# A change to a kernel

A Trainium2 kernel in Tile for eight cores. Each change is traced through the code before it is run; then its result is given, and at the end why.

## The inputs

From the reference program:

~~~python
D_MODEL = 1024
BATCH = 1
SEQ = 512
DEPTH = 1
CHUNK = 128
SGU_HEADS = 8
SGU_HEAD_DIM = D_MODEL // SGU_HEADS
SGU_WIDTH = SGU_HEADS * SGU_HEAD_DIM
POOL_WINDOWS = (2, 4, 8, 16)
POOL_GROUPS = len(POOL_WINDOWS)
POOL_WIDTH = D_MODEL
POOL_GROUP_DIM = POOL_WIDTH // POOL_GROUPS
N_BRANCHES = 2
SPLIT_SGU = 2 * SGU_WIDTH
SPLIT_POOL = SPLIT_SGU + POOL_WIDTH
IN_WIDTH = SPLIT_POOL + N_BRANCHES * D_MODEL
N_EXPERTS = 16
N_EXPERT_GROUPS = 4
EXPERTS_PER_GROUP = N_EXPERTS // N_EXPERT_GROUPS
TOP_K = 2
D_EXPERT = D_MODEL // 2
N_MOD = 6
EPS = 1e-6
kernel_name = 'hybrid_sgu_pool_grouped_moe_adaln'
_drawn_inputs = setup_float32
def setup_float32(seed: int = 0) -> dict:
    key = jax.random.key(0)
    ks = jax.random.split(key, 24)
    f32 = jnp.float32
    nrm = lambda k, shape, s: jax.random.normal(k, shape, f32) * s
    L, D = DEPTH, D_MODEL
    return {
        'x': nrm(ks[0], (BATCH, SEQ, D), 1.0),
        'c': nrm(ks[1], (BATCH, D), 1.0),
        'w_ada': nrm(ks[2], (L, D, N_MOD * D), 0.5 * D ** -0.5),
        'b_ada': nrm(ks[3], (L, N_MOD * D), 0.02),
        'norm_mix_g': 1.0 + nrm(ks[4], (L, D), 0.02),
        'w_in': nrm(ks[5], (L, D, IN_WIDTH), D ** -0.5),
        'v_norm_g': 1.0 + nrm(ks[6], (L, SGU_WIDTH), 0.02),
        'sgu_w': nrm(ks[7], (L, SGU_HEADS, CHUNK, CHUNK), CHUNK ** -0.5),
        'sgu_b': 1.0 + nrm(ks[8], (L, SGU_HEADS, CHUNK), 0.1),
        'pool_w': nrm(ks[9], (L, POOL_GROUPS, POOL_GROUP_DIM, POOL_GROUP_DIM), POOL_GROUP_DIM ** -0.5),
        'pool_scale': 1.0 + nrm(ks[10], (L, POOL_WIDTH), 0.1),
        'w_branch_a': nrm(ks[11], (L, SGU_WIDTH, D), SGU_WIDTH ** -0.5),
        'w_branch_b': nrm(ks[12], (L, POOL_WIDTH, D), POOL_WIDTH ** -0.5),
        'w_out': nrm(ks[13], (L, D, D), D ** -0.5),
        'norm_ffn_g': 1.0 + nrm(ks[14], (L, D), 0.02),
        'router_w': nrm(ks[15], (D, N_EXPERTS), D ** -0.5),
        'router_bias': nrm(ks[16], (N_EXPERTS,), 0.01),
        'w_exp_gate': nrm(ks[17], (L, N_EXPERTS, D, D_EXPERT), D ** -0.5),
        'w_exp_up': nrm(ks[18], (L, N_EXPERTS, D, D_EXPERT), D ** -0.5),
        'w_exp_down': nrm(ks[19], (L, N_EXPERTS, D_EXPERT, D), D_EXPERT ** -0.5),
        'final_norm_g': 1.0 + nrm(ks[20], (D,), 0.02),
    }
def setup_float32(seed=0):
    import zlib
    import numpy as np
    out = dict(_drawn_inputs(seed))
    spreads = {}
    factors = {'norm_mix_g': 6.159,
     'v_norm_g': 17.753,
     'final_norm_g': 8.116,
     'norm_ffn_g': 8.0,
     'router_bias': 4.248}
    for name, (base, spread) in spreads.items():
        noise = np.random.default_rng([zlib.crc32(name.encode()), seed]).standard_normal(out[name].shape)
        drawn = base * np.exp(spread * noise) if base else spread * noise
        out[name] = jnp.asarray(drawn.astype(out[name].dtype))
    for name, factor in factors.items():
        out[name] = (out[name] * factor).astype(out[name].dtype)
    return out
def setup_inputs():
    return {k: jnp.asarray(v).astype(jnp.bfloat16) for k, v in setup_float32(0).items()}
~~~

## The kernel

This version passes the check below. Parts that the changes do not touch are left out, as marked.

~~~python
import numpy as np
import ml_dtypes
from contextlib import ExitStack
import concourse.bass as bass
from concourse import mybir
AF = mybir.ActivationFunctionType
OP = mybir.AluOpType
AX = mybir.AxisListType
BF = mybir.dt.bfloat16
F32 = mybir.dt.float32
F16 = mybir.dt.float16
GROUP = [list(range(8))]
EPS = 1e-6
SYNC = mybir.DependencyInfo(mybir.DependencyClass.Sync, mybir.DependencyReason.DATA)
ALL = ("core_a", "core_b", "hbm")
# ... lines 16 to 23 stand in the diff
I32 = mybir.dt.int32
def input_shard_spec():
    return {
        "c": (None, ALL),
        "w_ada": (None, ALL, None),
        "norm_ffn_g": (None, ALL),
        "v_norm_g": (None, ALL),
        "sgu_w": (None, ALL, None, None),
# ... lines 32 to 43 left out
def _const_tables():
    bf = ml_dtypes.bfloat16
    i = np.arange(128)
    ident = np.eye(128, dtype=np.float32)
    causal_t = (i[:, None] <= i[None, :]).astype(np.float32)
    before = (i[:, None] < i[None, :]).astype(np.float32)
    ones = np.ones((128, 128), np.float32)
    mats = np.concatenate([ident, causal_t, before, ones], axis=1).astype(bf)
    band = np.zeros((4, 128, 4, 128), np.float32)
    for g, w in enumerate((2, 4, 8, 16)):
        d = i[None, :] - i[:, None]
        inside = ((d >= 0) & (d < w)).astype(np.float32)
        first = inside / np.minimum(i + 1, w)[None, :].astype(np.float32) - ident
        hi = first.astype(bf).astype(np.float32)
        band[g, :, 0] = hi
        band[g, :, 1] = first - hi
        band[g, :, 2] = inside / w - ident
        dp = d + 128
# ... lines 62 to 74 stand in the diff
    iota_x = np.ascontiguousarray(np.broadcast_to(beyond, (128, NX)).astype(np.float16)).view(bf)
    pi_x = np.ascontiguousarray(beyond.reshape(TX, 128).T).astype(np.float32)
    return np.ascontiguousarray(np.concatenate(bits, axis=1)).view(bf), band, iota_x, pi_x
def kernel(tc, ins, outs):
    nc = tc.nc
    V, S, T, G = nc.vector, nc.scalar, nc.tensor, nc.gpsimd
    out = outs[0]
# ... lines 82 to 87 left out
    sb = es.enter_context(tc.sbuf_pool(name="sb", bufs=1))
    wk = es.enter_context(tc.sbuf_pool(name="wk", bufs=2))
    dr = es.enter_context(tc.tile_pool(name="dr", bufs=1, space=bass.MemoryType.DRAM))
    pm = es.enter_context(tc.psum_pool(name="pm", bufs=8))
    def bank(shape=(128, 512), name="mm", dtype=F32):
        return pm.tile(list(shape), dtype, name=name, tag="mm")
    def after(dma, *insts):
        for i in insts:
            tc.add_manual_dep(dma.ins, i.ins.name, SYNC, reason="load order")
        return dma
    S.preload_act_table(AF.Gelu_apprx_tanh)
    cT = sb.tile([128, 1], BF, name="cT")
    nc.sync.dma_start(cT[:], ins["c"][0, :].rearrange("(p o) -> p o", o=1))
# ... lines 101 to 114 stand in the diff
    load_x(0)
    load_x(1)
    bmix = sb.tile([128, 2, 8], BF, name="bmix")
    nc.sync.dma_start(bmix[:], ins["b_ada"][0, 0:2048].rearrange("(m p j) -> p m j", m=2, j=8))
    gmix = sb.tile([128, 8], BF, name="gmix")
    nc.sync.dma_start(gmix[:], ins["norm_mix_g"][0, :].rearrange("(p j) -> p j", j=8))
    load_x(2)
# ... lines 122 to 124 left out
    tgrp = tpid // 2
    win_v = ins["w_in"][0, :, :].rearrange("(p j) e -> p j e", j=8)
    def win_tile(name, n):
        return sb.tile([128, 8, n], BF, name=name, tag=name)
    w_v, w_p, w_u, w_ga, w_gb = (
        win_tile(nm, n) for nm, n in (("w_v", 128), ("w_p", 128), ("w_u", 128), ("w_ga", 128), ("w_gb", 128))
    )
    hh8 = sb.tile([128, 8, 512], BF, name="hh8", tag="hh8")
    hl8 = sb.tile([128, 8, 512], F16, name="hl8", tag="hl8")
    hh = [hh8[:, j, :] for j in range(8)]
    hl = [hl8[:, j, :] for j in range(8)]
# ... lines 136 to 144 left out
    fgrow = sb.tile([128, 128], BF, name="fgrow")
    paced = []
    def load(dst, src, *deps, q=nc.sync):
        paced.append(after(q.dma_start(dst, src), *deps, *paced[-3:-2]))
    def load_win(t, col, *deps):
        load(t[:], win_v[:, :, bass.ds(col, t.shape[2])], *deps)
    def load_kp(t, name, *deps):
        load(t[:], ins[name][0, :, :].rearrange("(p j) e -> p j e", j=8), *deps)
    wgu, wd = {}, {}
    def load_gate_up(e, *deps, tag=None, q=nc.sync):
        if tag:
            t = sb.tile([128, 2, 8, 256], BF, name=f"wgu{e}", tag=tag)
        else:
            t = r_p[:].rearrange("p h r f -> p (h r f)")[:, e * 4096 : (e + 1) * 4096]
            t = t.rearrange("p (i j f) -> p i j f", i=2, j=8)
        for i, nm in enumerate(("w_exp_gate", "w_exp_up")):
            load(t[:, i], ins[nm][0, e, :, :].rearrange("(p j) f -> p j f", j=8), *deps, q=q)
        wgu[e] = t
    def load_down(es_, tag, q=nc.sync):
        t = sb.tile([128, len(es_), 2, 1024], BF, name=f"wd{es_[0]}", tag=tag)
        for n, e in enumerate(es_):
            load(t[:, n], ins["w_exp_down"][0, e, :, :].rearrange("(a p) d -> p a d", p=128), q=q)
            wd[e] = t[:, n]
    def loads_1(dep):
        for half in range(2):
            j = slice(4 * half, 4 * half + 4)
            load(w_v[:, j, :], win_v[:, j, bass.ds(pid * 128 + 1024, 128)], *([] if half else [dep]))
        load_win(w_p, pid * 128 + 2048)
        load_win(w_u, pid * 128)
        load_win(w_ga, pid * 128 + 3072)
        load(band[:], band_d[bass.ds(grp * 128, 128), :].rearrange("p (k q) -> p k q", k=4))
        nc.sync.dma_start(wpool[:], ins["pool_w"][0, 0, :, :].rearrange("(j p) e -> p j e", p=128))
        load(wada[:, 2048:4096], ins["w_ada"][0, :, 2048:4096])
        load(wada[:, 4096:6144], ins["w_ada"][0, :, 4096:6144])
        load(tab[:, 128:], tab_d[:, 128:])
    def loads_rms():
# ... lines 181 to 187 left out
        nc.sync.dma_start(
            rows5[1:5, :], ins["b_ada"][0, 2048:6144].rearrange("(m q) -> m q", m=4)[:, bass.ds(pid * 128, 128)]
# ... lines 190 to 196 left out
    def loads_3(dep):
        load_kp(wo, "w_out", dep)
        nc.sync.dma_start(fgrow[:], ins["final_norm_g"][:].partition_broadcast(128))
    r_mod = sb.tile([128, 8, 16], F32, name="r_mod")
    r_m2 = sb.tile([128, 8, 4], F32, name="r_m2")
    r_st = sb.tile([128, 8, 24], F32, name="r_st")
    r_ya = sb.tile([128, 2, 8, 512], BF, name="r_ya")
    r_yb = [sb.tile([128, 8, 512], BF, name=f"r_yb{i}") for i in range(2)]
    r_p = sb.tile([128, 2, 8, 512], BF, name="r_p")
    r_mg = [sb.tile([128, 8, 256], BF, name=f"r_mg{i}") for i in range(3)]
# ... lines 207 to 214 stand in the diff
        return 2 if len(t.shape) == 4 else 1
    class Exchange:
        def __init__(self, cc, tiles):
            self.cc, self.sem = cc, {}
            sems = list(cc.sems)
            for t in tiles:
                self.sem[id(t)] = [sems.pop() for _ in range(pieces(t))]
        def run(self, dst, src, **pattern):
            sem = self.sem[id(dst)].pop()
            if len(dst.shape) == 4:
                dst = dst[:, 1 - len(self.sem[id(dst)])]
            flat = dst[:].rearrange("p r f -> p (r f)") if "sizes" in pattern else dst[:]
            inc = self.cc.remote_dma_broadcast_einops(flat, src, remote_sem=sem, **pattern)
            self.cc.wait_inc(sem, inc, acquire=[dst[:]])
        def gather(self, dst, src):
            self.run(dst, src, repeat="R p f -> S p R f")
        def gather_pj(self, dst, src):
            self.run(dst, src, repeat="R (q j) f -> S (R q) (j f)", sizes={"j": 8})
        def alltoall(self, dst, src):
            self.run(dst, src, rearrange="R p (S d) -> S p R d")
        def alltoall_pj(self, dst, src):
            self.run(dst, src, rearrange="R (q j) (S f) -> S (R q) (j f)", sizes={"j": 8, "S": 8})
    arrive = [r_mod, r_m2, r_st, r_ya, *r_yb, r_p, *r_mg, r_mg3, r_sl, *r_rt, *r_x]
    E = mybir.EngineType
    es.enter_context(tc.manual_schedule(engines={E.PE, E.Activation, E.DVE, E.Pool, E.SP}))
    main = tc.collective(replica_groups=GROUP, shared_outs=[t[:] for t in arrive], sems=sum(map(pieces, arrive)))
# ... lines 241 to 246 stand in the diff
    G.memset(eps1[:], EPS)
    def rsqrt(dst, src, n):
        G.tensor_tensor(dst, src, mhalf[:, 0:n], OP.pow)
    def rsqrt_mean(dst, ssq, l):
        S.activation(l, ssq, AF.Ln, scale=1.0 / 1024, bias=eps1[:])
        S.activation(dst, l, AF.Exp, scale=-0.5)
    def lo16(ap):
# ... lines 254 to 257 left out
    S.activation(cth[:], cT[:], AF.Tanh, scale=0.5)
    cact = sb.tile([128, 1], F32, name="cact")
    V.scalar_tensor_tensor(cact[:], cth[:], 1.0, cT[:], OP.add, OP.mult)
# ... lines 261 to 263 left out
    def warm(n, *deps):
        ps = bank(name="warm") if n else None
        for i in range(n):
            mm = T.matmul(ps[:], wz[:, 0:128], wz[:, 128:640], start=True, stop=True)
            if i == 0:
                after(mm, *deps)
# ... lines 270 to 272 left out
    for ch in (0, 2):
        S.activation(junk[:], x[:, ch, :], AF.Square, accum_out=ssx[:, ch : ch + 1])
    warm(6)
    ps_md = bank((128, 16, 32), "ps_md")
    cact32 = cact2[:].unsqueeze(1).to_broadcast([128, 16, 2])
    for m in range(2):
        w = wada[:, m * 1024 : (m + 1) * 1024].rearrange("p (q j) -> p j q", j=8)
        for j in range(8):
            mm = T.matmul(ps_md[:, m * 8 + j, :], w[:, j, :], cact32, start=True, stop=True)
        if m == 0:
            after(load_x(3), mm)
            warm(1)
    mods = sb.tile([128, 16], F32, name="mods")
    got_mods = V.tensor_reduce(mods[:], ps_md[:, :, 0:2], axis=AX.X, op=OP.add)
    ex.gather(r_mod, mods[:])
    loads_1(got_mods)
    V.scalar_tensor_tensor(junk2[:], x[:, 1, :], 1.0, x[:, 1, :], OP.mult, OP.mult, accum_out=ssx[:, 1:2])
    xps = [bank((128, 2, 512), f"xps{i}", BF) for i in range(4)]
    for ch in range(4):
        warm((2, 0, 0, 0)[ch])
        for j in range(8):
            T.transpose(
                xps[j % 4][:, j // 4, ch * 128 : (ch + 1) * 128],
                x[:, ch, :].rearrange("t (p j) -> t j p", j=8)[:, j, :], ident,
            )
    mod1 = sb.tile([128, 16], F32, name="mod1")
    V.tensor_reduce(mod1[:], r_mod[:].rearrange("p r f -> p f r"), axis=AX.X, op=OP.add)
    V.tensor_tensor(mod1[:], mod1[:], bmix[:].rearrange("p m j -> p (m j)"), OP.add)
    amix = sb.tile([128, 8], F32, name="amix")
    V.scalar_tensor_tensor(amix[:], mod1[:, 8:16], 1.0, gmix[:], OP.add, OP.mult)
# ... lines 303 to 307 left out
    ps_v = bank(name="ps_v")
    vb = sb.tile([128, 128], F32, name="vb")
    ps_sc = bank((128, 4, 2), "ps_sc")
# ... lines 311 to 315 left out
    ps_vb = bank((128, 128), "ps_vb")
    rms_d = dr.tile([128, 4], F32, name="rms_d")
    def v_shift():
        shift_col(0, w_v)
        V.tensor_reduce(vcol[:], ps_sc[:, 0, :], axis=AX.X, op=OP.add)
        V.tensor_scalar(vdiag[:], ident, vcol[:], None, OP.mult)
    hk = {k: sb.tile([128, 512], F32, name=f"hk{k}", tag=t) for k, t in ((2, "f0"), (6, "f1"))}
    def h_in(k):
        ps = xps[k % 4][:, k // 4, :]
        if k in hk:
            S.activation(hk[k][:], ps, AF.Copy, scale=amix[:, k : k + 1])
            G.tensor_copy(hh[k], hk[k][:])
            n = 256 if k == 6 else 512
            G.tensor_tensor(hl[k][:, 0:n], hk[k][:, 0:n], hh[k][:, 0:n], OP.subtract)
        else:
            S.activation(hh[k], ps, AF.Copy, scale=amix[:, k : k + 1])
# ... lines 332 to 335 left out
    def v_in(ns):
        for n in ns:
            i, k = "hl".index(vseq[n][0]), int(vseq[n][1])
            for ch in range(4):
                c = slice(ch * 128, (ch + 1) * 128)
                T.matmul(
                    ps_v[:, c], (hh, hl)[i][k][:, c], w_v[:, k, :],
                    start=(n == 0 and ch == 0), stop=(n == 15), skip_group_check=True,
# ... lines 344 to 352 left out
    S.activation(junk[:], x[:, 3, :], AF.Square, accum_out=ssx[:, 3:4])
    S.activation(vb[:], ps_vb[:], AF.Copy)
    V.tensor_scalar(msx[:], ssx[:], 1.0 / 1024, EPS, OP.mult, OP.add)
# ... lines 356 to 362 left out
    for ch in range(4):
        V.scalar_tensor_tensor(
            vpre[:, ch, :], ps_v[:, ch * 128 : (ch + 1) * 128], rstdx[:, ch : ch + 1], vb[:], OP.mult, OP.add
        )
        if ch % 2:
            S.activation(vg[:, ch - 1 : ch + 1, :], vpre[:, ch - 1 : ch + 1, :], AF.Gelu_apprx_tanh)
    for ch in range(4):
        got_st = V.bn_stats(st[:, ch * 6 : ch * 6 + 6], vg[:, ch, :])
    ex.gather(r_st, st[:])
    pTh = sb.tile([128, 4, 128], BF, name="pTh")
    pTl = sb.tile([128, 4, 128], F16, name="pTl")
    def pool_in(ch):
        ps = bank((128, 128))
        for k in range(8):
            for i, h in enumerate((hh, hl)):
                T.matmul(
                    ps[:], h[k][:, ch * 128 : (ch + 1) * 128], w_p[:, k, :],
                    start=(k == 0 and i == 0), stop=(k == 7 and i == 1),
                )
        S.activation(pTh[:, ch, :], ps[:], AF.Copy, scale=rstdx[:, ch : ch + 1])
        V.scalar_tensor_tensor(pTl[:, ch, :], ps[:], rstdx[:, ch : ch + 1], pTh[:, ch, :], OP.mult, OP.subtract)
    def pool_window(hf):
        ps_q = bank((128, 256), "ps_q")
        for ch in (2 * hf, 2 * hf + 1):
# ... lines 387 to 390 left out
            for i, (l, b, n) in enumerate(seq):
                T.matmul(
                    o[:, 0:n], l, band[:, b, 0:n], start=(i == 0), stop=(i == len(seq) - 1), skip_group_check=True
# ... lines 394 to 399 left out
    for ch in range(3):
# ... lines 401 to 406 left out
    for ch in range(4):
# ... lines 408 to 412 left out
    def chan_major(w, ps=None, ks=range(8)):
        ps = ps or bank()
# ... lines 415 to 426 left out
    for ch in range(4):
# ... lines 428 to 435 left out
        ps = bank((128, 256))
# ... lines 437 to 457 left out
    for ch in range(4):
# ... lines 459 to 478 left out
    for ch in range(4):
# ... lines 480 to 521 left out
    shf, gf = mod[:, 1:2], mod[:, 3:4]
    gmh = sb.tile([128, 1], F32, name="gmh")
    V.tensor_scalar(gmh[:], mod[:, 0:1], 0.5, None, OP.mult)
    gp = sb.tile([128, 1], F32, name="gp")
    V.scalar_tensor_tensor(gp[:], mod[:, 2:3], 1.0, gffn, OP.add, OP.mult)
    rwg = sb.tile([128, 16], F32, name="rwg")
    V.tensor_scalar(rwg[:], rw[:], gp[:], None, OP.mult)
    shb = sb.tile([128, 128], F32, name="shb")
    V.tensor_scalar(shb[:], ones, shf, None, OP.mult)
    gfd = sb.tile([128, 128], BF, name="gfd")
    G.tensor_scalar(gfd[:], ident, gf, None, OP.mult)
    def gate(n, ps):
# ... lines 534 to 536 left out
        S.activation(t[:], pre[:], AF.Tanh, scale=0.5, bias=scol[:, n + 1 : n + 2])
        return t
    chan_major(w_ga, ps_ga, range(4, 8))
# ... lines 540 to 543 left out
    def branch_a(qt):
        c = slice(qt * 128, (qt + 1) * 128)
        ps_a = bank((128, 128))
        for k in range(8):
            for i in range(2):
                r = r_ya[:, qt // 2, k, i * 256 + (qt % 2) * 128 : i * 256 + (qt % 2) * 128 + 128]
                T.matmul(ps_a[:], wa[:, k, :], lo16(r) if i else r, start=(k == 0 and i == 0), stop=(k == 7 and i == 1))
        V.scalar_tensor_tensor(m2[:, c], ta[:, c], 1.0, ps_a[:], OP.add, OP.mult)
    def branch_b(t0, n):
        c = slice(t0, t0 + n)
        ps_b = bank((128, n))
        for k in range(8):
            for i in range(2):
                r = r_yb[t0 // 256][:, k, i * 256 + t0 % 256 : i * 256 + t0 % 256 + n]
                T.matmul(ps_b[:], wb[:, k, :], lo16(r) if i else r, start=(k == 0 and i == 0), stop=(k == 7 and i == 1))
        m1 = sb.tile([128, n], F32, name=f"m1_{t0}")
        V.scalar_tensor_tensor(m1[:], tb[:, c], 1.0, ps_b[:], OP.add, OP.mult)
        V.tensor_tensor(m1[:], m1[:], m2[:, c], OP.add)
        mg = sb.tile([128, 2 * n], BF, name=f"mg{t0}")
        S.activation(mg[:, 0:n], m1[:], AF.Copy)
        got_mg = V.tensor_tensor(lo16(mg[:, n : 2 * n]), m1[:], mg[:, 0:n], OP.subtract)
        ex.gather_pj(r_mg[t0 // 128] if n == 128 else r_mg3, mg[:])
# ... lines 566 to 572 left out
    for t0 in (384, 448):
        got_mg = branch_b(t0, 64)
    ps_sl = bank((128, 16), "ps_sl")
# ... lines 576 to 578 left out
    ex.gather(r_sl, slp[:])
    load_gate_up(0, got_mg)
# ... lines 581 to 584 left out
    ps_lg = bank((128, 3, 17), "ps_lg")
    def out_proj(t0, n):
        c = slice(t0, t0 + n)
        ps_o = bank((128, n))
        for k in range(8):
            for i in range(2):
                r = (r_mg[t0 // 128] if n == 128 else r_mg3[:, t0 % 128 // 64])[:, k, i * n : (i + 1) * n]
                T.matmul(ps_o[:], wo[:, k, :], lo16(r) if i else r, start=(k == 0 and i == 0), stop=(k == 7 and i == 1))
        V.scalar_tensor_tensor(x1[:, c], ps_o[:], gmh[:], xT[:, c], OP.mult, OP.add)
        S.activation(xsq[:].rearrange("p a b -> p (a b)")[:, c], x1[:, c], AF.Square)
    ps_l3 = bank((128, 17), "ps_l3")
    def partials(qt):
        xq = x1[:, qt * 128 : (qt + 1) * 128]
        lq = ps_l3 if qt == 3 else ps_lg[:, qt, :]
        T.matmul(lq[:, 0:16], xq, rwg[:], start=(qt % 3 == 0), stop=True, skip_group_check=True)
        T.matmul(lq[:, 16:17], xsq[:, qt, :], ones32[:, 0:1], start=False, stop=True, skip_group_check=True)
# ... lines 601 to 609 left out
    ex.gather(r_rt[0], rt[:, 0:3, :].rearrange("p c e -> p (c e)"))
    S.preload_act_table_set("natural_log_exp_and_others")
    partials(3)
    got_rt = V.tensor_copy(rt[:, 3, :], ps_l3[:])
    ps_x2 = [bank((128, 128), f"ps_x2{i}") for i in range(4)]
    for qt in range(4):
        T.matmul(ps_x2[qt][:], x1[:, qt * 128 : (qt + 1) * 128], ident32[:], start=True, stop=True)
    ex.gather(r_rt[1], rt[:, 3, :])
    V.tensor_reduce(shl[:], r_sl[:].rearrange("p r f -> p f r"), axis=AX.X, op=OP.add)
    load_gate_up(1, got_rt)
    load_gate_up(2, tag="hh8")
    R = sb.tile([128, 4, 17], F32, name="R")
    rv = [t[:].rearrange("p r (c e) -> p c e r", e=17) for t in r_rt]
    rc = (slice(0, 3), slice(3, 4))
    for i in range(2):
        V.tensor_reduce(R[:, rc[i], 16:17], rv[i][:, :, 16:17, :], axis=AX.X, op=OP.add)
    for i in range(2):
        got_R = V.tensor_reduce(R[:, rc[i], 0:16], rv[i][:, :, 0:16, :], axis=AX.X, op=OP.add)
    def t4(name, n=4, dt=F32):
        return sb.tile([128, 4, n], dt, name=name)
    rstd2 = sb.tile([128, 4], F32, name="rstd2")
    rsqrt_mean(rstd2[:], R[:, :, 16], sb.tile([128, 4], F32, name="ln2")[:])
    lg = t4("lg", 16)
    V.tensor_tensor(lg[:], R[:, :, 0:16], rstd2[:].unsqueeze(2).to_broadcast([128, 4, 16]), OP.mult)
    V.tensor_tensor(lg[:], lg[:], shl[:].unsqueeze(1).to_broadcast([128, 4, 16]), OP.add)
    mx = sb.tile([128, 4], F32, name="mx")
    V.tensor_reduce(mx[:], lg[:], axis=AX.X, op=OP.max)
    V.tensor_tensor(lg[:], lg[:], mx[:].unsqueeze(2).to_broadcast([128, 4, 16]), OP.subtract)
    ez = t4("ez", 16)
    S.activation(ez[:], lg[:], AF.Exp)
    x1n = sb.tile([128, 4, 128], BF, name="x1n")
    for ch in range(4):
        S.activation(x1n[:, ch, :], ps_x2[ch][:], AF.Copy, scale=rstd2[:, ch : ch + 1])
    S.preload_act_table(AF.Silu)
    sm = sb.tile([128, 4], F32, name="sm_")
    got_sm = V.tensor_reduce(sm[:], ez[:], axis=AX.X, op=OP.add)
    sel = t4("sel", 16)
    G.tensor_tensor(
        sel[:], rbias[:].unsqueeze(1).to_broadcast([128, 4, 16]), sm[:].unsqueeze(2).to_broadcast([128, 4, 16]), OP.mult
    )
    G.tensor_tensor(sel[:], sel[:], ez[:], OP.add)
# ... lines 651 to 653 left out
    V.tensor_tensor(
        pairs[:], pairb[:].rearrange("p g s -> p (g s)").unsqueeze(1).to_broadcast([128, 4, 24]),
        sm[:].unsqueeze(2).to_broadcast([128, 4, 24]), OP.mult,
    )
    V.tensor_tensor(pair[:], pair[:], pairs[:].rearrange("p c (g s) -> p (c g) s", g=4), OP.add)
    score = t4("score")
    V.tensor_reduce(score[:].rearrange("p c g -> p (c g)"), pair[:], axis=AX.X, op=OP.max)
    E4 = sb.tile([128, 4, 4, 4], F32, name="E4")
    V.tensor_tensor(
        E4[:], score[:].unsqueeze(3).to_broadcast([128, 4, 4, 4]),
        score[:].unsqueeze(2).to_broadcast([128, 4, 4, 4]), OP.subtract,
    )
    V.tensor_tensor(
        E4[:], E4[:], c_tie.rearrange("p (a b) -> p a b", a=4).unsqueeze(1).to_broadcast([128, 4, 4, 4]), OP.is_gt
    )
    Mb = sb.tile([128, 16], BF, name="Mb")
    V.tensor_reduce(Mb[:].rearrange("p (c g) -> p c g", c=4), E4[:], axis=AX.X, op=OP.min)
    Mf = Mb[:]
    tmp = sb.tile([128, 16, 4], F32, name="tmp")
    tmg = sb.tile([128, 16, 4], F32, name="tmg")
    two = sb.tile([128, 4, 2, 4], F32, name="two")
    selg, pg, rk, cw = t4("selg"), t4("pg"), t4("rk"), t4("cw")
    ca = sb.tile([128, 4, 4, 4], F32, name="ca")
    cs = sb.tile([128, 4], F32, name="cs")
    cwb = t4("cwb", 4, BF)
    dg2 = sb.tile([128, 4, 128], F16, name="dg2")
    Mx = Mf.unsqueeze(2).to_broadcast([128, 16, 4])
    V.tensor_tensor(tmp[:], ez[:].rearrange("p c (g e) -> p (c g) e", g=4), Mx, OP.mult)
    G.tensor_tensor(tmg[:], sel[:].rearrange("p c (g e) -> p (c g) e", g=4), Mx, OP.mult)
    tg = tmg[:].rearrange("p (c g) e -> p c g e", c=4)
    G.tensor_tensor(two[:], tg[:, :, 0:2, :], tg[:, :, 2:4, :], OP.add)
    G.tensor_tensor(selg[:], two[:, :, 0, :], two[:, :, 1, :], OP.add)
    warm(5)
    warm(12, got_R)
    ps_k = bank((128, 16), "ps_k")
    part = dict(skip_group_check=True)
    T.matmul(ps_k[:], ones, c_base, start=True, stop=False, **part)
# ... lines 691 to 740 stand in the diff
    V.scalar_tensor_tensor(cw[:], rk[:], 2.5, pg[:], OP.is_gt, OP.mult)
# ... lines 742 to 771 stand in the diff
    over = nc.values_load(flag[0:1, 0:1], min_val=0, max_val=1)
    def beyond():
        flat = [
            t[:].rearrange("p h r f -> p (h r f)" if len(t.shape) == 4 else "p r f -> p (r f)")
            for t in (r_ya, *r_yb, *r_mg, r_mg3)
        ]
        Px = [flat[0][:, i * NX : (i + 1) * NX] for i in range(3)] + [flat[6][:, 0:NX]]
# ... lines 779 to 791 left out
        with tc.collective(replica_groups=GROUP, shared_outs=[rx2, ry2], sems=2) as cc:
            more = Exchange(cc, [rx2, ry2])
            for ch in range(4):
                V.tensor_scalar(Px[ch], lo16(iox), slot[:, ch : ch + 1], None, OP.is_equal)
            for g in range(4):
                ps = bank((128, CX))
                for ch in range(4):
                    T.matmul(
                        ps[:], x1n[:, ch, :], Px[ch][:, g * CX : (g + 1) * CX], start=(ch == 0), stop=(ch == 3)
                    )
                V.tensor_scalar(
                    big[:, 2 * g : 2 * g + 2, :], ps[:].unsqueeze(1).to_broadcast([128, 2, CX]), gp[:], shf,
                    OP.mult, OP.add,
                )
            more.alltoall_pj(rx2, big.rearrange("p s c -> p (s c)"))
            ps = bank((4, CX))
            for ch in range(4):
                own = Px[ch].rearrange("p (g c) -> p g c", g=4)[:, bass.ds(tgrp, 1), :].rearrange("p o c -> p (o c)")
                T.matmul(ps[:], cwb[:, ch, :], own, start=(ch == 0), stop=(ch == 3))
            V.tensor_copy(cwx4[:], ps[:])
            for e in range(4):
                ps = bank((128, CX))
                T.matmul(ps[:], ident[0:4, e : e + 1].to_broadcast([4, 128]), cwx4[:], start=True, stop=True)
                V.tensor_copy(cwx[:, e, :], ps[:])
            for t in range(TX):
                V.tensor_scalar(PTx[t], srow[:, 0:512], pix[:, t : t + 1], None, OP.is_equal)
            for e in range(4):
                for a in range(2):
                    two = []
                    for i in range(2):
                        ps = bank((128, CX))
                        for k in range(8):
                            T.matmul(
                                ps[:], wgu[e][:, i, k, a * 128 : (a + 1) * 128], rx2[:, k, :],
                                start=(k == 0), stop=(k == 7),
                            )
                        two.append(ps)
                    S.activation(tmps[0], two[0][:], AF.Silu)
                    V.tensor_tensor(tmps[1], tmps[0], two[1][:], OP.mult)
                    V.tensor_tensor(acts[2 * e + a], tmps[1], cwx[:, e, :], OP.mult)
            for d in range(8):
                ps = bank((128, CX))
                for k in range(8):
                    T.matmul(
                        ps[:], wd[k // 2][:, k % 2, d * 128 : (d + 1) * 128], acts[k], start=(k == 0), stop=(k == 7)
# ... lines 837 to 839 left out
        ry = ry2.rearrange("p (g h) c -> p g h c", h=2)
        V.tensor_tensor(
            ysx.rearrange("p (g c) -> p g c", g=4), ry[:, :, 0, :], ry[:, :, 1, :], OP.add
        )
        for t in range(TX):
            ps = bank((128, 128))
            T.matmul(ps[:], ysx[:, t * 128 : (t + 1) * 128], gfd[:], start=True, stop=True)
            V.tensor_copy(ysTx[:, t, :], ps[:])
        for ch in range(4):
            for t in range(TX):
                T.matmul(
# ... lines 851 to 862 stand in the diff
    rso = sb.tile([128, 4], F32, name="rso")
# ... lines 864 to 951 stand in the diff
            for ch in (2 * h, 2 * h + 1):
# ... lines 953 to 965 stand in the diff
~~~

## The check

Each version is built for the chip and then run in the instruction-level simulator with its race detector on. The run must end, and the outputs must be finite and agree with the reference within bounds. A version can fail by a data race, a semaphore race, a deadlock, NaN or inf, wrong values, a read of memory that it has not written, or a refusal by the build. The simulator fills memory that was never written with NaN and refuses most reads of bytes that still belong to an earlier tile. Tile gives a tile its slot at its first write; tiles of one tag take their slots in the order in which the code first writes them, while other ready work may be reordered; a deadlock over slots is found when the kernel is built.

## Change 1, to the kernel above

~~~diff
--- before.py
+++ after.py
@@ -16,8 +16,12 @@
 QUAD = ("core_a", "core_b")
 C = 160
 NS = 4 * C
-H = C // 2
-TH = (4 * H + 127) // 128
+HS = (C - 64, 64)
+OFF = (0, C - 64)
+TS = (4 * HS[0] // 128, 4 * HS[1] // 128)
+NT = sum(TS)
+PART_SCALE = float(ml_dtypes.bfloat16((C - 0.3) / HS[0]))
+assert PART_SCALE * HS[0] <= C < PART_SCALE * (HS[0] + 1)
 CX = 512 - C
 NX = 4 * CX
 TX = NX // 128
@@ -62,13 +66,12 @@
         band[g, :, 3] = ((dp >= 0) & (dp < w)).astype(np.float32) / w
     band = band.reshape(4 * 128, 512).astype(bf)
     slot_id = (512 * np.arange(4)[:, None] + np.arange(C)[None, :] + 1).reshape(-1)
-    back = np.zeros((2, TH * 128))
-    back[:, : 4 * H] = slot_id.reshape(4, 2, H).transpose(1, 0, 2).reshape(2, 4 * H)
+    back = np.concatenate([slot_id.reshape(4, C)[:, o : o + n].reshape(-1) for o, n in zip(OFF, HS)])
     iota = np.broadcast_to(slot_id, (128, NS)).astype(np.float16)
     base = np.broadcast_to(np.tile(512 * np.arange(4) + 1, 4) / 128.0, (128, 16)).astype(np.float16)
     tie = np.where(np.arange(4)[:, None] <= np.arange(4)[None, :], -1e-30, 0.0).reshape(-1)
     small = tie.astype(np.float32)
-    small = np.concatenate([np.broadcast_to(small, (128, small.size)), back.reshape(2 * TH, 128).T], axis=1)
+    small = np.concatenate([np.broadcast_to(small, (128, small.size)), back.reshape(NT, 128).T], axis=1)
     parts = (mats, iota, base, small.astype(np.float32))
     bits = [np.ascontiguousarray(a).view(np.uint16) for a in parts]
     beyond = (512 * np.arange(4)[:, None] + C + np.arange(CX)[None, :] + 1).reshape(-1)
@@ -101,14 +104,14 @@
     wada = sb.tile([128, 6144], BF, name="wada", tag="wada")
     for m in range(2):
         nc.sync.dma_start(wada[:, m * 1024 : (m + 1) * 1024], ins["w_ada"][0, :, m * 1024 : (m + 1) * 1024])
-    TW = 512 + NS + 16 + 32 + 4 * TH
+    TW = 512 + NS + 16 + 32 + 2 * NT
     tab = sb.tile([128, TW], BF, name="tab")
     nc.sync.dma_start(tab[:, 0:128], tab_d[:, 0:128])
     ident, causal_t, before, ones = (tab[:, k * 128 : (k + 1) * 128] for k in range(4))
     iota = tab[:, 512 : 512 + NS].bitcast(F16)
     c_base = tab[:, 512 + NS : 528 + NS].bitcast(F16)
     small = tab[:, 528 + NS : TW].bitcast(F32)
-    c_tie, c_pi = small[:, 0:16], small[:, 16 : 16 + 2 * TH]
+    c_tie, c_pi = small[:, 0:16], small[:, 16 : 16 + NT]
     x = sb.tile([128, 4, 1024], BF, name="x", tag="big0")
     def load_x(ch):
         return nc.sync.dma_start(x[:, ch, :], ins["x"][0, ch * 128 : (ch + 1) * 128, :])
@@ -207,8 +210,8 @@
     r_mg3 = sb.tile([128, 2, 8, 128], BF, name="r_mg3")
     r_sl = sb.tile([128, 8, 16], F32, name="r_sl")
     r_rt = [sb.tile([128, 8, 17 * n], F32, name=f"r_rt{n}") for n in (3, 1)]
-    r_x = [sb.tile([128, 8, H], BF, name=f"r_x{i}") for i in range(2)]
-    r_y = [sb.tile([128, 8, H], BF, name=f"r_y{i}") for i in range(2)]
+    r_x = [sb.tile([128, 8, n], BF, name=f"r_x{i}") for i, n in enumerate(HS)]
+    r_y = [sb.tile([128, 8, n], BF, name=f"r_y{i}") for i, n in enumerate(HS)]
     r_o = [sb.tile([128, 8, 128], BF, name=f"r_o{i}") for i in range(4)]
     r_ss = [sb.tile([128, 8, 2], F32, name=f"r_ss{i}") for i in range(2)]
     def pieces(t):
@@ -241,6 +244,8 @@
     ex = Exchange(main.__enter__(), arrive)
     mhalf = sb.tile([128, 4], F32, name="mhalf")
     G.memset(mhalf[:], -0.5)
+    part_scale = sb.tile([128, 128], BF, name="part_scale")
+    G.memset(part_scale[:], PART_SCALE)
     ones32 = sb.tile([128, 128], F32, name="ones32")
     G.memset(ones32[:], 1.0)
     eps1 = sb.tile([128, 1], F32, name="eps1")
@@ -691,50 +696,63 @@
     T.matmul(ps_k[:], before, Mb[:], start=False, stop=False, **part)
     for d in range(1, 4):
         T.matmul(ps_k[:, 4 * d : 16], ones, Mb[:, 0 : 16 - 4 * d], start=False, stop=(d == 3), **part)
-    ps_top = bank((128, 4), "ps_top")
+    ps_top = bank((128, 2, 4), "ps_top")
     for ch in range(4):
-        T.matmul(ps_top[:], ones, Mb[:, ch * 4 : ch * 4 + 4], start=(ch == 0), stop=(ch == 3))
+        T.matmul(ps_top[:, 0, :], ones, Mb[:, ch * 4 : ch * 4 + 4], start=(ch == 0), stop=(ch == 3), **part)
+    for ch in range(2):
+        T.matmul(ps_top[:, 1, :], part_scale[:], Mb[:, ch * 4 : ch * 4 + 4], start=False, stop=(ch == 1), **part)
     warm(1)
     Q = sb.tile([128, 16], F32, name="Q")
     V.tensor_tensor(Q[:], ps_k[:], Mf, OP.mult)
     top = sb.tile([128, 1], F32, name="top")
-    V.tensor_reduce(top[:], ps_top[:], axis=AX.X, op=OP.max)
+    V.tensor_reduce(top[:], ps_top[:], axis=AX.XY, op=OP.max)
     slot = sb.tile([128, 4], F32, name="slot")
     V.tensor_reduce(slot[:], Q[:].rearrange("p (c g) -> p c g", c=4), axis=AX.X, op=OP.add)
     P = sb.tile([128, 4, NS], BF, name="P", tag="big0")
+    Pv = P[:].rearrange("p a (g c) -> p a g c", g=4)
+    iotav = iota.rearrange("p (g c) -> p g c", g=4)
+    cuts = [slice(OFF[h], OFF[h] + HS[h]) for h in range(2)]
+    def permutation(h, ch):
+        V.tensor_scalar(Pv[:, ch, :, cuts[h]], iotav[:, :, cuts[h]], slot[:, ch : ch + 1], None, OP.is_equal)
     for ch in range(4):
-        V.tensor_scalar(P[:, ch, :], iota, slot[:, ch : ch + 1], None, OP.is_equal)
+        permutation(0, ch)
     for ch in range(4):
         S.activation(dg2[:, ch, :], ident, AF.Copy, scale=slot[:, ch : ch + 1])
-    V.tensor_reduce(pg[:], tmp[:].rearrange("p (c g) e -> p c e g", c=4), axis=AX.X, op=OP.add)
     flag = sb.tile([128, 1], I32, name="flag")
-    V.tensor_scalar(flag[:], top[:], float(C), None, OP.is_gt)
-    xs = sb.tile([128, 2, 4, 2, H], BF, name="xs", tag="xs")
-    ps_xs = [[bank((128, 2, H), f"ps_xs{h}{i}") for i in range(2)] for h in range(2)]
-    for ch in range(4):
-        for h in range(2):
+    xs_all = sb.tile([128, 8 * C], BF, name="xs", tag="xs")
+    xs = [xs_all[:, 8 * OFF[h] : 8 * OFF[h] + 8 * HS[h]] for h in range(2)]
+    def sort_slots(h):
+        ps = [bank((128, 2, HS[h]), f"ps_xs{h}{i}") for i in range(2)]
+        for ch in range(4):
             for g in range(4):
-                c0 = g * C + h * H
                 T.matmul(
-                    ps_xs[h][g // 2][:, g % 2, :], x1n[:, ch, :], P[:, ch, c0 : c0 + H],
+                    ps[g // 2][:, g % 2, :], x1n[:, ch, :], Pv[:, ch, g, cuts[h]],
                     start=(ch == 0 and g % 2 == 0), stop=(ch == 3), skip_group_check=True,
                 )
-    got_xs = []
-    for h in range(2):
-        V.tensor_scalar(xs[:, h, 0:2, 0, :], ps_xs[h][0][:], gp[:], shf, OP.mult, OP.add)
-        S.activation(xs[:, h, 2:4, 0, :], ps_xs[h][1][:], AF.Identity, scale=gp[:], bias=shf)
-        for i in range(2):
-            g = slice(2 * i, 2 * i + 2)
-            last = V.tensor_copy(xs[:, h, g, 1, :], xs[:, h, g, 0, :])
-        got_xs.append(last)
+        return ps
+    def twice(h, i, ps):
+        dst = xs[h].rearrange("p (g s c) -> p g s c", g=4, s=2)[:, 2 * i : 2 * i + 2]
+        src = ps[i][:].unsqueeze(2).to_broadcast([128, 2, 2, HS[h]])
+        if i:
+            return S.activation(dst, src, AF.Identity, scale=gp[:], bias=shf)
+        return V.tensor_scalar(dst, src, gp[:], shf, OP.mult, OP.add)
+    ps_xs = [sort_slots(0)]
+    permutation(1, 0)
+    permutation(1, 1)
+    got_xs = twice(0, 0, ps_xs[0])
+    twice(0, 1, ps_xs[0])
+    permutation(1, 2)
+    permutation(1, 3)
+    ps_xs.append(sort_slots(1))
+    twice(1, 1, ps_xs[1])
+    V.tensor_reduce(pg[:], tmp[:].rearrange("p (c g) e -> p c e g", c=4), axis=AX.X, op=OP.add)
     other = selg[:].unsqueeze(2).to_broadcast([128, 4, 4, 4])
     mine = selg[:].unsqueeze(3).to_broadcast([128, 4, 4, 4])
     G.tensor_tensor(ca[:], mine, other, OP.subtract)
-    for h in range(2):
-        ex.alltoall_pj(r_x[h], xs[:, h].rearrange("p g h c -> p (g h c)"))
-    load_gate_up(3, got_xs[1], tag="hl8", q=G)
-    load_down([0, 1, 2], "wada", q=G)
-    load_down([3], "wd3", q=G)
+    ex.alltoall_pj(r_x[0], xs[0])
+    load_gate_up(3, got_xs, tag="hl8")
+    load_down([0, 1, 2], "wada")
+    load_down([3], "wd3")
     tieb = c_tie.rearrange("p (a b) -> p a b", a=4).unsqueeze(1).to_broadcast([128, 4, 4, 4])
     V.tensor_tensor(ca[:], ca[:], tieb, OP.is_gt)
     V.tensor_reduce(rk[:], ca[:], axis=AX.X, op=OP.add)
@@ -742,30 +760,32 @@
     V.tensor_reduce(cs[:], cw[:], axis=AX.X, op=OP.add)
     V.reciprocal(cs[:], cs[:])
     V.tensor_tensor(cwb[:], cw[:], cs[:].unsqueeze(2).to_broadcast([128, 4, 4]), OP.mult)
+    twice(1, 0, ps_xs[1])
+    ex.alltoall_pj(r_x[1], xs[1])
+    V.tensor_scalar(flag[:], top[:], float(C), None, OP.is_gt)
     srow = sb.tile([128, 640], F16, name="srow")
-    PT = r_ya[:].rearrange("p h r f -> p (h r f)")[:, 0 : 2 * TH * 512].rearrange("p (t n) -> p t n", t=2 * TH)
+    PT = [w[:, k : k + 4, :].rearrange("p k n -> p (k n)") for w in (w_v, w_p, w_ga) for k in (0, 4)]
     ps_sr = bank()
     T.matmul(ps_sr[:], ones, dg2[:].rearrange("p a b -> p (a b)"), start=True, stop=True)
     S.activation(srow[:, 0:512], ps_sr[:], AF.Copy)
     cwr = sb.tile([128, 4, C], BF, name="cwr")
-    cw4 = sb.tile([4, C], BF, name="cw4")
-    Pg = P[:].rearrange("p a (g c) -> p a g c", g=4)
-    warm(5)
-    for t in range(2 * TH):
-        V.tensor_scalar(PT[:, t, :], srow[:, 0:512], c_pi[:, t : t + 1], None, OP.is_equal)
+    cw4 = sb.tile([128, C], BF, name="cw4")
+    warm(2)
+    for t in range(NT):
+        V.tensor_scalar(PT[t], srow[:, 0:512], c_pi[:, t : t + 1], None, OP.is_equal)
     def weight_rows():
-        ps_cw = bank((4, C))
+        ps_cw = bank((128, C))
         for ch in range(4):
             T.matmul(
-                ps_cw[:], cwb[:, ch, :], Pg[:, ch, bass.ds(tgrp, 1), :].rearrange("p o c -> p (o c)"),
-                start=(ch == 0), stop=(ch == 3),
+                ps_cw[:], cwb[:, ch, :].unsqueeze(1).to_broadcast([128, 32, 4]),
+                Pv[:, ch, bass.ds(tgrp, 1), :].rearrange("p o c -> p (o c)"), start=(ch == 0), stop=(ch == 3),
             )
         S.activation(cw4[:], ps_cw[:], AF.Copy)
     def spread_rows():
         for e2 in range(2):
             ps = bank((128, 2, C))
             for e in range(2):
-                one = ident[0:4, 2 * e2 + e : 2 * e2 + e + 1].to_broadcast([4, 128])
+                one = ident[:, 2 * e2 + e : 2 * e2 + e + 1].to_broadcast([128, 128])
                 T.matmul(ps[:, e, :], one, cw4[:], start=True, stop=True)
             S.activation(cwr[:, 2 * e2 : 2 * e2 + 2, :], ps[:], AF.Copy)
     main.__exit__(None, None, None)
@@ -851,12 +871,10 @@
                     ps_x2[ch][:], PTx[t][:, ch * 128 : (ch + 1) * 128], ysTx[:, t, :], start=False,
                     stop=(t == TX - 1), skip_group_check=True,
                 )
-    yt = sb.tile([128, 2, 8, H], BF, name="yt", tag="xs")
-    yts = [yt[:, h] for h in range(2)]
-    ys = sb.tile([128, 2, TH * 128], BF, name="ys")
-    if TH * 128 > 4 * H:
-        G.memset(ys[:, :, 4 * H :], 0.0)
-    ysT = sb.tile([128, 2 * TH, 128], BF, name="ysT")
+    yt_all = sb.tile([128, 8 * C], BF, name="yt", tag="xs")
+    yts = [yt_all[:, 8 * OFF[h] : 8 * OFF[h] + 8 * HS[h]].rearrange("p (s c) -> p s c", s=8) for h in range(2)]
+    ys = [sb.tile([128, 4 * n], BF, name=f"ys{h}") for h, n in enumerate(HS)]
+    ysT = sb.tile([128, NT, 128], BF, name="ysT")
     sso = sb.tile([128, 4], F32, name="sso")
     snd = [sb.tile([128, 128], BF, name=f"snd{ch}") for ch in range(4)]
     ssr = sb.tile([128, 4], F32, name="ssr")
@@ -864,88 +882,80 @@
     act_t = [sb.tile([128, C], BF, name=f"act{i}") for i in range(8)]
     ots = [sb.tile([128, 8, 128], BF, name=f"ot{ch}", tag=("gate0", "gate1", "qh", "ya")[ch]) for ch in range(4)]
     ln3 = sb.tile([128, 4], F32, name="ln3")
-    def rest(tail):
-        aT = []
-        def expert_in(e, a, ps=None, hs=range(2)):
-            ps = ps or bank((128, 2, C))
-            for h in hs:
-                for i in range(2):
-                    for k in range(8):
-                        T.matmul(
-                            ps[:, i, h * H : (h + 1) * H], wgu[e][:, i, k, a * 128 : (a + 1) * 128], r_x[h][:, k, :],
-                            start=(h == 0 and i == 0 and k == 0), stop=(k == 7), skip_group_check=True,
-                        )
+    def rest(tail, early):
+        def expert_in(e, a, h):
+            ps = bank((128, 2, HS[h]))
+            for i in range(2):
+                for k in range(8):
+                    T.matmul(
+                        ps[:, i, :], wgu[e][:, i, k, a * 128 : (a + 1) * 128], r_x[h][:, k, :],
+                        start=(i == 0 and k == 0), stop=(k == 7), skip_group_check=True,
+                    )
             return ps
-        def expert_mul(ps):
-            sgl = wk.tile([128, C], BF, name="sgl")
+        def expert_mul(ps, h):
+            sgl = wk.tile([128, HS[h]], BF, name=f"sgl{h}")
             S.activation(sgl[:], ps[:, 0, :], AF.Silu)
-            su = wk.tile([128, C], BF, name="su", bufs=4)
+            su = wk.tile([128, HS[h]], BF, name=f"su{h}", bufs=4)
             V.tensor_tensor(su[:], sgl[:], ps[:, 1, :], OP.mult)
             return su
-        def expert_act(e, a, su):
-            act = act_t[2 * e + a]
-            V.tensor_tensor(act[:], su[:], cwr[:, e, :], OP.mult)
-            aT.append(act)
-        ps0 = [expert_in(0, a, hs=(0,)) for a in range(2)]
-        weight_rows()
-        early = [(0, a, expert_mul(expert_in(0, a, ps0[a], hs=(1,)))) for a in range(2)]
-        spread_rows()
-        for e, a, su in early:
-            expert_act(e, a, su)
-        for e, a in [(e, a) for e in range(1, 4) for a in range(2)]:
-            expert_act(e, a, expert_mul(expert_in(e, a)))
+        def expert_act(e, a, h, su):
+            V.tensor_tensor(act_t[2 * e + a][:, cuts[h]], su[:], cwr[:, e, cuts[h]], OP.mult)
+        def experts(es_, h):
+            for e in es_:
+                for a in range(2):
+                    expert_act(e, a, h, expert_mul(expert_in(e, a, h), h))
         def half_out(h):
-            c = slice(h * H, (h + 1) * H)
-            for i, (d0, n) in enumerate(((0, 5), (5, 2), (7, 1))):
-                py = bank((128, n, H))
-                for d, k in [(d, k) for d in range(n) for k in range(7)] + [(d, 7) for d in range(n)]:
-                    T.matmul(
-                        py[:, d, :], wd[k // 2][:, k % 2, (d0 + d) * 128 : (d0 + d + 1) * 128], aT[k][:, c],
-                        start=(d == 0 and k == 0), stop=(k == 7), skip_group_check=True,
-                    )
-                if i == 1:
-                    S.activation(yts[h][:, d0 : d0 + n, :], py[:], AF.Copy)
-                else:
-                    V.tensor_copy(yts[h][:, d0 : d0 + n, :], py[:])
+            if h == 0:
+                pys = [bank((128, 4, HS[0])) for _ in range(2)]
+                for k in range(8):
+                    for d in range(8):
+                        T.matmul(
+                            pys[d // 4][:, d % 4, :], wd[k // 2][:, k % 2, d * 128 : (d + 1) * 128],
+                            act_t[k][:, cuts[0]], start=(d % 4 == 0 and k == 0), stop=(k == 7), skip_group_check=True,
+                        )
+                V.tensor_copy(yts[0][:, 0:4, :], pys[0][:])
+                S.activation(yts[0][:, 4:8, :], pys[1][:], AF.Copy)
+            else:
+                for i, (d0, n) in enumerate(((0, 5), (5, 2), (7, 1))):
+                    py = bank((128, n, HS[1]))
+                    for d, k in [(d, k) for d in range(n) for k in range(7)] + [(d, 7) for d in range(n)]:
+                        T.matmul(
+                            py[:, d, :], wd[k // 2][:, k % 2, (d0 + d) * 128 : (d0 + d + 1) * 128],
+                            act_t[k][:, cuts[1]], start=(d == 0 and k == 0), stop=(k == 7), skip_group_check=True,
+                        )
+                    if i == 1:
+                        S.activation(yts[1][:, d0 : d0 + n, :], py[:], AF.Copy)
+                    else:
+                        V.tensor_copy(yts[1][:, d0 : d0 + n, :], py[:])
             tail.alltoall(r_y[h], yts[h].rearrange("p s c -> p (s c)"))
-        def add_pair(h):
+        def half_back(h):
             ry = r_y[h][:].rearrange("p (g h) c -> p g h c", h=2)
-            yh = ys[:, h, 0 : 4 * H].rearrange("p (g c) -> p g c", g=4)
-            (V if h else G).tensor_tensor(yh, ry[:, :, 0, :], ry[:, :, 1, :], OP.add)
-        def half_back(h):
-            n = TH if h == 0 else 2
+            yh = ys[h][:].rearrange("p (g c) -> p g c", g=4)
+            V.tensor_tensor(yh, ry[:, :, 0, :], ry[:, :, 1, :], OP.add)
+            n = TS[0] if h == 0 else TS[1] - 1
             pz = bank((128, n, 128))
-            pzs = [pz[:, t, :] for t in range(n)] + [bank((128, 128))[:] for t in range(TH - n)]
-            for t in range(TH):
-                T.matmul(pzs[t], ys[:, h, t * 128 : (t + 1) * 128], gfd[:], start=True, stop=True)
-            V.tensor_copy(ysT[:, h * TH : h * TH + n, :], pz[:, 0:n, :])
-            if TH > n:
-                S.activation(ysT[:, h * TH + 2, :], pzs[2], AF.Copy)
+            pzs = [pz[:, t, :] for t in range(n)] + [bank((128, 128))[:] for t in range(TS[h] - n)]
+            for t in range(TS[h]):
+                T.matmul(pzs[t], ys[h][:, t * 128 : (t + 1) * 128], gfd[:], start=True, stop=True)
+            t0 = h * TS[0]
+            V.tensor_copy(ysT[:, t0 : t0 + n, :], pz[:])
+            if TS[h] > n:
+                S.activation(ysT[:, t0 + n, :], pzs[n], AF.Copy)
         def unsort(h, ch):
-            for t in range(h * TH, h * TH + TH):
+            for t in range(h * TS[0], h * TS[0] + TS[h]):
                 T.matmul(
-                    ps_x2[ch][:], PT[:, t, ch * 128 : (ch + 1) * 128], ysT[:, t, :],
-                    start=False, stop=(t == 2 * TH - 1), skip_group_check=True,
+                    ps_x2[ch][:], PT[t][:, ch * 128 : (ch + 1) * 128], ysT[:, t, :],
+                    start=False, stop=True, skip_group_check=True,
                 )
-        half_out(0)
-        add_pair(0)
-        half_out(1)
-        S.preload_act_table_set("natural_log_exp_and_others")
-        half_back(0)
-        for ch in range(4):
-            unsort(0, ch)
-        add_pair(1)
-        half_back(1)
-        for ch in range(4):
-            unsort(1, ch)
-            jk = wk.tile([128, 128], BF, name="jk")
-            S.activation(jk[:], ps_x2[ch][:], AF.Square, accum_out=sso[:, ch : ch + 1])
-            V.tensor_tensor(snd[ch][:], ps_x2[ch][:], fgrow[:], OP.mult)
-            if ch % 2:
-                tail.gather(r_ss[ch // 2], sso[:, ch - 1 : ch + 1])
-                tail.gather(r_o[ch - 1], snd[ch - 1][:])
+        def pair_done(h):
+            for ch in (2 * h, 2 * h + 1):
+                V.tensor_tensor(snd[ch][:], ps_x2[ch][:], fgrow[:], OP.mult)
+                jk = wk.tile([128, 128], BF, name="jk")
+                S.activation(jk[:], ps_x2[ch][:], AF.Square, accum_out=sso[:, ch : ch + 1])
+                if ch % 2:
+                    tail.gather(r_ss[h], sso[:, ch - 1 : ch + 1])
                 tail.gather(r_o[ch], snd[ch][:])
-        for h in range(2):
+        def pair_out(h):
             c = slice(2 * h, 2 * h + 2)
             V.tensor_reduce(ssr[:, c], r_ss[h][:].rearrange("p r c -> p c r"), axis=AX.X, op=OP.add)
             rsqrt_mean(rso[:, c], ssr[:, c], ln3[:, c])
@@ -953,13 +963,45 @@
                 ot = ots[ch]
                 V.tensor_scalar(ot[:], r_o[ch][:], rso[:, ch : ch + 1], None, OP.mult)
                 nc.sync.dma_start(out[0, ch * 128 : (ch + 1) * 128, :], ot[:].rearrange("p r d -> p (r d)"))
-    def to_the_end():
+        ps0 = [expert_in(0, a, 0) for a in range(2)]
+        weight_rows()
+        su0 = [expert_mul(ps0[a], 0) for a in range(2)]
+        spread_rows()
+        for a in range(2):
+            expert_act(0, a, 0, su0[a])
+        experts((1, 2, 3), 0)
+        experts((0,), 1)
+        half_out(0)
+        experts((1, 2), 1)
+        half_back(0)
+        experts((3,), 1)
+        for ch in range(2):
+            unsort(0, ch)
+        if early:
+            pair_done(0)
+        S.preload_act_table_set("natural_log_exp_and_others")
+        half_out(1)
+        for ch in range(2, 4):
+            unsort(0, ch)
+        if early:
+            pair_out(0)
+        half_back(1)
+        if not early:
+            for ch in range(2):
+                unsort(1, ch)
+            pair_done(0)
+            pair_out(0)
+        for ch in range(2, 4):
+            unsort(1, ch)
+        pair_done(1)
+        pair_out(1)
+    def to_the_end(early):
         arrive = [*r_y, *r_ss, *r_o]
         with tc.collective(replica_groups=GROUP, shared_outs=[t[:] for t in arrive], sems=len(arrive)) as cc:
-            rest(Exchange(cc, arrive))
+            rest(Exchange(cc, arrive), early)
     with tc.If(over != 0, preferred_fallthrough_block=False) as cmp:
         beyond()
-        to_the_end()
+        to_the_end(False)
     with cmp.Else():
-        to_the_end()
+        to_the_end(True)
     es.close()
~~~

### Trace

1. The diff in order.
- Constants: `H`, `TH` give way to `HS=(96,64)`, `OFF=(0,96)`, `TS=(3,2)`, `NT=5`, plus `PART_SCALE` and an assert.
- Tables: `back` and `small` are rebuilt, `TW` and `c_pi` resized.
- `r_x`, `r_y` become 96 and 64 wide.
- New `part_scale`, bf16 `[128,128]`, set by Pool.
- Routing: `ps_top` becomes `[128,2,4]`, `P` is written in two cuts, `xs` becomes flat `xs_all` (tag `xs`), and `twice` evacuates with a broadcast. `r_x[1]` is sent later, weight loads move to the SP queue, and `flag` and `pg` move.
- `PT` moves from `r_ya` into `w_v`, `w_p`, `w_ga`; `cw4` gets 128 partitions.
- Tail: `yt_all`, list `ys`, `ysT` with 5 blocks, and `rest(tail, early)` rewritten with an early output for the first two chunks.

2. Constants. 4·96/128=3 and 4·64/128=2. (160-0.3)/96=1.66354 rounds in bf16 (step 1/128) to 213/128=1.6640625. Times 96 is 159.75, at most 160; times 97 is 161.41, above it. The assert holds, and `G.memset` stores an exactly representable value.

3. Tables. `back` has 4·96+4·64=640=5·128 entries, so `back.reshape(NT, 128).T` is `[128,5]`. `small` has 16+5=21 floats, or 42 bf16 columns; `TW` adds 32+10=42. It starts at column 528+640=1168, byte 2336, a multiple of 4. Block `t` of `c_pi` holds group-major slots of the cut, the same order as `ys[h]` under "p (g c)". The two agree.

4. `ps_top`. Does the second group lose the first? Only `ch==0` of group 0 has start, which clears the bank's bits; columns 4 to 7 are then clear. The first `part_scale` matmul, with `start=False`, overwrites there and the second adds, which is what the Trainium skill's PSUM page gives for disjoint columns. `top` reduces `AX.XY` over all eight written columns into fp32. Closed.

5. `P`. For `h=0` all four `permutation(0, ch)` precede `sort_slots(0)`. For `h=1`, chunks 0 and 1, then 2 and 3, all precede `sort_slots(1)`. Each writes `[128,4,96]` or `[128,4,64]` from an equal view of `iota`. Both cuts together cover 160 columns of each group, so `weight_rows` reads no unwritten column.

6. `twice`. The source `[128,2,n]` becomes `[128,2,2,n]` with a zero step, and the destination is `[128,2,2,n]` inside `xs[h]`: three free dimensions, within the 4-D operand form. VectorE and ScalarE may both read PSUM. For `i=0` groups 0,1 and for `i=1` groups 2,3 are written, all four calls being present: (0,0), (0,1) before the `r_x[0]` send, (1,1) and (1,0) before the `r_x[1]` send. The columns are 768 plus 512, or 1280=8·160. Later writes to `xs[1]` do not overlap the bytes being sent from `xs[0]`.

7. Exchange. `alltoall_pj` splits 768 into S=8 by 96, giving destination "j f"=768, the flat size of `r_x[0]`; the second gives 512. Each has its own semaphore in `Exchange`, popped once. The order of sends is the same on every core, so no core waits on an unsent `r_x[1]` before sending its own.

8. Loads on SP. `load_gate_up(3, got_xs, tag="hl8")` writes 2·8·256·2=8192 bytes into the slot of `hl8`, 8·512·2=8192 bytes. `hl8`'s readers precede `got_xs` in the code. `wd` tags are unchanged. Nothing behind these loads on SP is needed by `got_xs`. No cycle appears.

9. `PT`. Five entries are used: two halves of `w_v`, two of `w_p`, the first of `w_ga`, each 4·128=512 contiguous columns. Does anything still read those weights? `v_in` and `v_shift`, `pool_in` and `chan_major(w_ga, ps_ga, range(4, 8))` all come earlier, and Tile records the write-after-read. Whether a left-out line gives another tile these tags is not visible; no printed tile has them. `beyond` overlays the exchange buffers, and the printed `Px` no longer touches `PT`.

10. `weight_rows`. The stationary `cwb` viewed `[128,32,4]` has 128 columns, column m being expert m%4. The output `[128,160]` fp32 is 640 bytes, in one bank. `spread_rows` contracts over 128 rows with column e of `ident`, picking row e of `cw4`, all of whose rows are written and finite. Is a two-dimensional free pattern legal for the stationary operand? The operand form holds it and its element count is 128; no printed rule refuses it. It remains a small build risk.

11. PSUM slots. `ps_x2` keeps four of eight. `sort_slots(0)` takes two and `sort_slots(1)` two more, after `ps_k` and `ps_top` have VectorE readers earlier in order. `ps_sr` needs a bank of `ps_xs[0]`, whose readers are already issued. In `rest`, `ps0` takes two, `ps_cw` a third; `spread_rows` follows `expert_mul`. `half_out(0)` holds two banks of 4·96·4=1536 bytes. `half_back(0)` uses 3·128·4=1536 bytes; `half_back(1)` uses two banks. No first write needs a release that stands behind it.

12. Expert loops. First trip (e=0,a=0,h=0): `[128,2,96]` starts once, and the `i=1` columns find clear bits. Cut 1 order: (0), then (1,2), then (3), so all eight `act_t` have both cuts before `half_out(1)`. `half_out(0)` comes after `experts((1,2,3),0)`, so all `act_t[k][:, 0:96]` exist. For `h=1`, 5+2+1=8 output blocks.

13. Early output. Slots go in token order: `before` within a chunk, `ones` for earlier chunks. With scaled counts at most 160, each group has at most 96 tokens in chunks 0 and 1, all in cut 0. `unsort(0,0..1)` is therefore complete for them, and the skipped `unsort(1,0..1)` would add zero. Otherwise `flag` is 1 and `rest(..., False)` does both. For chunks 2 and 3 both cuts are added, with `start=False` on bits set by the fp32 matmul. `flag` is written after `top` and before `values_load`.

14. Tail transfers. `pair_done` gathers every `r_o[ch]` and each `r_ss[h]` after its odd chunk: eight semaphores with `r_y`, each used once per branch. `pair_out(h)` reads `r_ss[h]` after the gather's wait. `yt_all` reuses tag `xs` with equal 2560 bytes, after both sends. The `Ln` set is loaded after the last `Silu`; later functions are `Copy`, `Square`, `Ln` and `Exp`.

15. `pg` is reduced before its reader `cw[:]`. Space grows by 256 bytes for `part_scale`, while `ysT`, `ys` and `tab` shrink. Removed `H`, `TH`, `Pg` are absent from printed remaining lines.

16. Weighing. No fault was followed to failure. The riskiest new access is the early read of `ps_x2[0..1]` before cut 1 returns, closed by `PART_SCALE * HS[0] <= C < PART_SCALE * (HS[0] + 1)` together with the `flag` branch. Next is `PT` over `w_v`, closed in the printed lines by earlier readers. The forecast is a pass.

Verdict before the run: it passes the check (chance of passing: 83 in 100).

### Result

The version was refused by the build.

~~~text
AssertionError: matmul: the stationary operand (lhsT) lowers to [[16, 128], [0, 32], [1, 4]], which must be a [K, M] pattern with exactly one free dimension (got 3 dims including the partition dim); slice or rearrange lhsT so its free dims merge (the compiler back end: "RHS AP can only have one free dimension")
~~~

## Trying a fix

The build refuses the stationary operand of `weight_rows`, whose legality step 10 left open. `cwb` is `[128, 4, 4]`, so its row holds 16 elements: `[16, 128]` is the partition dim, `[0, 32]` the repetition from `.unsqueeze(1).to_broadcast([128, 32, 4])`, and `[1, 4]` the experts. A step of 0 over 32 cannot merge with a step of 1 over 4, so two free dims remain where one is allowed. The changed `cwb` line sets it off. A repair needs a one-dim operand and must leave no row of `cw4` unwritten under the contraction. A replicated copy would cost 1024 bytes per partition of unknown room; four rows need none. The four coupled lines therefore return to four rows. The other printed stationary operands keep one free dim.

~~~diff
--- before.py
+++ after.py
@@ -770,13 +770,13 @@
     S.activation(srow[:, 0:512], ps_sr[:], AF.Copy)
     cwr = sb.tile([128, 4, C], BF, name="cwr")
-    cw4 = sb.tile([128, C], BF, name="cw4")
+    cw4 = sb.tile([4, C], BF, name="cw4")
     warm(2)
     for t in range(NT):
         V.tensor_scalar(PT[t], srow[:, 0:512], c_pi[:, t : t + 1], None, OP.is_equal)
     def weight_rows():
-        ps_cw = bank((128, C))
+        ps_cw = bank((4, C))
         for ch in range(4):
             T.matmul(
-                ps_cw[:], cwb[:, ch, :].unsqueeze(1).to_broadcast([128, 32, 4]),
+                ps_cw[:], cwb[:, ch, :],
                 Pv[:, ch, bass.ds(tgrp, 1), :].rearrange("p o c -> p (o c)"), start=(ch == 0), stop=(ch == 3),
             )
@@ -786,5 +786,5 @@
             ps = bank((128, 2, C))
             for e in range(2):
-                one = ident[:, 2 * e2 + e : 2 * e2 + e + 1].to_broadcast([128, 128])
+                one = ident[0:4, 2 * e2 + e : 2 * e2 + e + 1].to_broadcast([4, 128])
                 T.matmul(ps[:, e, :], one, cw4[:], start=True, stop=True)
             S.activation(cwr[:, 2 * e2 : 2 * e2 + 2, :], ps[:], AF.Copy)
~~~

`cwb[:, ch, :]` has one free dim of 4, the output and `cw4` have four rows, and `ident[0:4]` contracts exactly those, as in the passing version. Each row of `cwr` keeps its value, and neither SBUF nor PSUM use grows. The refusal stopped the build inside `rest`, so the rewritten tail, slot release and the early output have not yet been checked. A second fault hidden there is the main risk. Chance of passing: 77 in 100.

The patched version passed the check.

The run confirms that four-row `weight_rows` and `spread_rows` build and that the version with the rewritten tail passes. Both arms of the `tc.If` were built, but the messages do not show which arm the run took, so they do not show whether the early output was executed. The patched version was not run on a chip. The patch cures the fault for the check and adds no ordering. It gives up the 128-row `cw4` and the 128-row contraction in `spread_rows`. The four changed lines were run only together. The printed code shows no other place to mend.

## Why change 1 failed

The deciding rule is the build's own: the stationary operand must be a `[K, M]` pattern with exactly one free dimension, and a matching element count does not meet it. Before the change these lines were protected because `cwb[:, ch, :]` is one run of adjacent elements and `ident[0:4, ...].to_broadcast([4, 128])` is a single repeat.

On a chip. The build refuses this version, so no program exists and nothing reaches a chip.

The trace in hindsight. Step 10 went wrong. It quoted the right operand, "`cwb` viewed `[128,32,4]`", and asked whether "a two-dimensional free pattern" is legal for the stationary operand, then answered that "The operand form holds it and its element count is 128; no printed rule refuses it." The general operand form of several step and count pairs was taken to cover the stationary operand, and the suspicion was left as "a small build risk" instead of being followed. Step 16 carried the error on: it named the early read of `ps_x2[0..1]` and then `PT` as the riskiest points, left this operand out, and forecast a pass.

The printed stationary operands point the other way: those whose form is visible, such as `wgu[e][:, i, k, a * 128 : (a + 1) * 128]`, `x1n[:, ch, :]` and `ident[0:4, e : e + 1].to_broadcast([4, 128])`, each reduce to one step and count. The new `ident[:, 2 * e2 + e : 2 * e2 + e + 1].to_broadcast([128, 128])` did too; it went back to four rows only because `cw4` did.

The other steps name no second fault, and the patched version, which keeps those parts, passed the check.

To carry over. When a change gives a matmul a broadcast or rearranged stationary operand, write its step and count pairs and check that the free dimensions merge into one; a matching element count is not enough.
